# A change to a kernel

A Trainium2 kernel in Tile. Each change is traced through the code before it is run; then its result is given, and at the end why.

## The inputs

From the reference program:

~~~python
D_MODEL = 2048
BATCH = 1
SEQ = 256
DEPTH = 2
GRID_W = 64
CTX_LEN = 256
N_MIXERS = 3
EXPAND = 2
D_BRANCH = EXPAND * D_MODEL
FNET_GROUPS = 16
FNET_GROUP_DIM = D_BRANCH // FNET_GROUPS
ATTN_HEAD_DIM = 64
ATTN_Q_HEADS = D_BRANCH // ATTN_HEAD_DIM
ATTN_KV_HEADS = 8
ATTN_GROUP = ATTN_Q_HEADS // ATTN_KV_HEADS
WINDOW = 128
ATTN_BLOCK = 128
ROPE_BASE = 10000.0
GMLP_CHUNK = 128
GMLP_GROUPS = 16
GMLP_GROUP_DIM = D_BRANCH // GMLP_GROUPS
EPS = 1e-6
NEG_INF = -1e30
kernel_name = 'hybrid_fnet_swa_gmlp_prefix_dit'
_drawn_inputs = setup_inputs
def setup_inputs(seed: int = 0) -> dict:
    key = jax.random.key(seed)
    ks = jax.random.split(key, 18)
    n_of = [len(range(m, DEPTH, N_MIXERS)) for m in range(N_MIXERS)]
    kvw2 = 2 * ATTN_KV_HEADS * ATTN_HEAD_DIM
    def nrm(k, shape, s):
        return jax.random.normal(k, shape, jnp.float32) * s
    return {
        'x': nrm(ks[0], (BATCH, SEQ, D_MODEL), 1.0),
        'c': nrm(ks[1], (BATCH, D_MODEL), 1.0),
        'ctx': nrm(ks[2], (BATCH, CTX_LEN, D_MODEL), 1.0),
        'c_ctx': nrm(ks[3], (D_MODEL,), 1.0),
        'norm_g': 1.0 + nrm(ks[4], (DEPTH, D_MODEL), 0.02),
        'ada_w': nrm(ks[5], (DEPTH, D_MODEL, 3 * D_MODEL), 0.5 * D_MODEL ** -0.5),
        'ada_b': nrm(ks[6], (DEPTH, 3 * D_MODEL), 0.02),
        'w_out': nrm(ks[7], (DEPTH, D_BRANCH, D_MODEL), D_BRANCH ** -0.5),
        'fnet_w_in': nrm(ks[8], (n_of[0], D_MODEL, 2 * D_BRANCH), D_MODEL ** -0.5),
        'fnet_w_mix': nrm(ks[9], (n_of[0], FNET_GROUPS, FNET_GROUP_DIM, FNET_GROUP_DIM), FNET_GROUP_DIM ** -0.5),
        'attn_w_in': nrm(ks[10], (n_of[1], D_MODEL, 2 * D_BRANCH + kvw2), D_MODEL ** -0.5),
        'attn_sink': nrm(ks[11], (n_of[1], ATTN_Q_HEADS), 0.5),
        'gmlp_w_in': nrm(ks[12], (n_of[2], D_MODEL, 3 * D_BRANCH), D_MODEL ** -0.5),
        'gmlp_w_s': nrm(ks[13], (n_of[2], GMLP_GROUPS, GMLP_CHUNK, GMLP_CHUNK), GMLP_CHUNK ** -0.5),
        'gmlp_b_s': 1.0 + nrm(ks[14], (n_of[2], GMLP_GROUPS, GMLP_CHUNK), 0.02),
        'gmlp_ln_g': 1.0 + nrm(ks[15], (n_of[2], D_BRANCH), 0.02),
        'gmlp_ln_b': nrm(ks[16], (n_of[2], D_BRANCH), 0.02),
        'final_g': 1.0 + nrm(ks[17], (D_MODEL,), 0.02),
    }
def setup_inputs(seed=0):
    import zlib
    import numpy as np
    out = dict(_drawn_inputs(seed))
    spreads = {}
    factors = {'ctx': 4.084, 'norm_g': 8.0, 'ada_b': 4.499, 'attn_sink': 8.0, 'final_g': 2.823}
    for name, (base, spread) in spreads.items():
        noise = np.random.default_rng([zlib.crc32(name.encode()), seed]).standard_normal(out[name].shape)
        drawn = base * np.exp(spread * noise) if base else spread * noise
        out[name] = __import__('jax').numpy.asarray(drawn.astype(out[name].dtype))
    for name, factor in factors.items():
        out[name] = (out[name] * factor).astype(out[name].dtype)
    return out
~~~

## The kernel

This version passes the check below. Parts that the changes do not touch are left out, as marked.

~~~python
from contextlib import ExitStack, nullcontext
import numpy as np
import concourse.bass as bass
import concourse.tile as tile
from concourse import mybir
from concourse._compat import with_exitstack
from concourse.masks import make_identity
F32 = mybir.dt.float32
F32R = mybir.dt.float32r
AF = mybir.ActivationFunctionType
ALU = mybir.AluOpType
AX = mybir.AxisListType
P = 128
D = 2048
KT = D // P
DB = 4096
NB = DB // P
N = 256
G = 16
GD = 256
NE = 6
EPS = 1e-6
@with_exitstack
def tile_dit(ctx: ExitStack, tc: tile.TileContext, a: dict, out: bass.AP):
    nc = tc.nc
    V, S, PE, GP = nc.vector, nc.scalar, nc.tensor, nc.gpsimd
    const = ctx.enter_context(tc.tile_pool(name="const", bufs=1))
    rawp = ctx.enter_context(tc.tile_pool(name="raw", bufs=3))
    wsp = ctx.enter_context(tc.tile_pool(name="ws", bufs=6))
    actp = ctx.enter_context(tc.tile_pool(name="act", bufs=34))
    pp = ctx.enter_context(tc.tile_pool(name="ps", bufs=8, space=bass.MemoryType.PSUM))
    dram = ctx.enter_context(tc.tile_pool(name="dram", bufs=1, space=bass.MemoryType.DRAM))
    def psum():
        return pp.tile([P, 512], F32, tag="ps", name="ps")
    def raw(src, q=None):
        t = rawp.tile([P, D], F32, tag="raw", name="raw")
        n = src.shape[-1]
        last_dma[0] = (q or nc.sync).dma_start(t[:, :n], src).ins
        return t
    last_dma = [None]
    def act(dt=F32):
        return actp.tile([P, 512], dt, tag="act", name="act")
    def cload(name, shape, q=None, pool=const):
        t = pool.tile(shape, F32, tag=name, name=name)
        (q or nc.gpsimd).dma_start(t, a[name])
        return t
    def split(h, l, src):
        S.copy(h, src)
        V.tensor_tensor(l, src, h.bitcast(F32), op=ALU.subtract)
    def half_split(t, i):
        h = wsp.tile([P, 1024], F32R, tag="ws", name="wh")
        l = wsp.tile([P, 1024], F32R, tag="ws", name="wl")
        split(h, l, t[:, i * 1024 : (i + 1) * 1024])
        return h, l
    def ws_split(t):
        return [half_split(t, i) for i in range(2)]
    def mm3(o, wh, wl, xh, xl, start, stop):
        PE.matmul(o, wh, xh, start=start, stop=False)
        PE.matmul(o, wh, xl, start=False, stop=False)
        PE.matmul(o, wl, xh, start=False, stop=stop)
    def rsqrt(pool, src, w, tag):
        v = pool.tile([P, w], F32, tag=tag + "v", name=tag + "v")
        t = pool.tile([P, w], F32, tag=tag + "s", name=tag + "s")
        r = pool.tile([P, w], F32, tag=tag + "r", name=tag + "r")
        V.tensor_scalar(v, src, 1.0 / D, EPS, op0=ALU.mult, op1=ALU.add)
        GP.tensor_tensor(r, v, mhalf[:, 0:w], op=ALU.pow)
        V.tensor_tensor(t, r, r, op=ALU.mult)
        V.scalar_tensor_tensor(t, t, -0.5, v, op0=ALU.mult, op1=ALU.mult)
        V.scalar_tensor_tensor(r, t, 1.5, r, op0=ALU.add, op1=ALU.mult)
        return r
    ident = const.tile([P, P], F32, name="ident")
    make_identity(nc, ident)
    ones = const.tile([P, 1], F32, name="ones")
    GP.memset(ones, 1.0)
    mhalf = const.tile([P, 4], F32, name="mhalf")
    GP.memset(mhalf, -0.5)
    def bcast_rows(r4, dst):
        o = psum()
        for t in range(4):
            PE.matmul(o[:, t * P : (t + 1) * P], r4[:, t : t + 1].broadcast_to([P, P]), ident, start=True, stop=True)
        S.copy(dst, o)
    gs0 = const.tile([P, KT, 2], F32, name="gs0")
    sh0 = const.tile([P, KT, 2], F32, name="sh0")
    gt0 = const.tile([P, KT, 2], F32, name="gt0")
    gs1 = const.tile([P, KT, 2], F32, name="gs1")
    sh1 = const.tile([P, KT, 2], F32, name="sh1")
    gt1 = const.tile([P, KT, 1], F32, name="gt1")
    cc = cload("cc", [P, KT, 2], nc.sync)
    adab = cload("adab", [P, 2, 3, KT, 2], nc.scalar)
    ng = cload("ng", [P, 2, KT, 2], nc.scalar)
    S.activation(cc, cc, AF.Silu)
    c32 = const.tile([P, KT, 32], F32, name="c32")
    GP.memset(c32, 0.0)
    V.tensor_copy(c32[:, :, 0:2], cc)
    sel = const.tile([P, 2], F32, name="sel")
    V.tensor_reduce(sel, ident.rearrange("p (c s) -> p s c", s=32)[:, 0:2, :], axis=AX.X, op=ALU.add)
    def load_uh(g, kh, ld=raw):
        v = ld(a["wu"][g, kh])[:, : 8 * 2 * 127].rearrange("p (k s c) -> p k s c", k=8, s=2)
        m = wsp.tile([P, 8, 127], F32, tag="ws", name="wm")
        GP.tensor_tensor(m, v[:, :, 0, :], v[:, :, 1, :], op=ALU.subtract)
        V.tensor_tensor(v[:, :, 0, :], v[:, :, 0, :], v[:, :, 1, :], op=ALU.add)
        return v[:, :, 0, :], m
    def split_uh(v, m, nms=("m", "p")):
        fl = {}
        for nm, t in [(nm, {"m": m, "p": v}[nm]) for nm in nms]:
            l = wfp.tile([P, 8, 127], F32R, tag="wf", name=f"w{nm}l")
            h = wfp.tile([P, 8, 127], F32R, tag="wf", name=f"w{nm}h")
            split(h, l, t)
            fl[nm] = (h, l)
        return fl
    def load_u(g):
        return [split_uh(*f) for f in [load_uh(g, kh) for kh in range(2)]]
    lay0 = ctx.enter_context(ExitStack())
    adap = lay0.enter_context(tc.tile_pool(name="ada", bufs=1))
    r_bc = adap.tile([P, 512], F32, name="r_bc")
    hx = []
    rawx = [[None, None] for _ in range(8)]
    us = ctx.enter_context(ExitStack())
    sta = ctx.enter_context(ExitStack())
    sx = sta.enter_context(tc.tile_pool(name="sx", reuse_waits="tile", bufs=1))
    zd = [dram.tile([P, 512], F32, name=f"zd{b}") for b in range(NE)]
    wu0 = []
    with tc.tile_pool(name="st", reuse_waits="tile", bufs=1, side="right") as st:
        xn = [[act() for _ in range(4)] for _ in range(4)]
        dm = sx.tile([P, 2, N], F32, name="dm")
        for s in range(2):
            for c in range(4):
                for t in (2 * s, 2 * s + 1):
                    nc.sync.dma_start(xn[t][c], a["x2"][t * P : (t + 1) * P, c * 512 : (c + 1) * 512])
            if s == 0:
                nc.sync.dma_start(dm, a["dmat"])
        ss = st.tile([P, 4, 4], F32, name="ss")
        rr = st.tile([P, 4], F32, name="rr")
        f0 = st.tile([P, KT, 2], F32, name="f0")
        sh16 = st.tile([P, KT, 2], F32, name="sh16")
        cnt = [0]
        def raw_st(src, nb=0):
            cnt[0] += 1
            if cnt[0] % 5 < 3:
                t = rawp.tile([P, D], F32, tag="raw", name="raw")
            else:
                t = st.tile([P, D], F32, tag="raw2", name="raw2", bufs=2)
            if nb:
                nc.sync.dma_start(t[:, : nb * 512].rearrange("p (b c) -> p b c", b=nb), src)
            else:
                nc.sync.dma_start(t[:, : src.shape[-1]], src)
            return t
        def ext(dt=F32):
            return st.tile([P, 512], dt, tag="ext", name="ext", bufs=16)
        dd = []
        rend = [None]
        def norm(s):
            for c in range(4):
                t = 2 * s
                dump = wsp.tile([P, 512], F32, tag="ws", name="dump")
                S.activation(dump, xn[t][c], AF.Square, accum_out=ss[:, t, c : c + 1])
                dump = wsp.tile([P, 512], F32, tag="ws", name="dump")
                V.tensor_tensor_reduce(dump, xn[t + 1][c], xn[t + 1][c], 1.0, 0.0, ALU.mult, ALU.add, ss[:, t + 1, c : c + 1])
            q = slice(2 * s, 2 * s + 2)
            s2 = st.tile([P, 2], F32, name=f"s2{s}")
            with tc.issue_after(rend[0]) if s else nullcontext():
                V.tensor_reduce(s2, ss[:, q, :], axis=AX.X, op=ALU.add)
            r = rsqrt(st, s2, 2, f"r{s}")
            dh = sx.tile([P, 2, N], F32R, name=f"dh{s}")
            dl = sx.tile([P, 2, N], F32R, name=f"dl{s}")
            for tt in range(2):
                S.activation(dh[:, tt], dm[:, tt], AF.Copy, scale=r[:, tt : tt + 1])
                V.scalar_tensor_tensor(dl[:, tt], dm[:, tt], r[:, tt : tt + 1], dh[:, tt].bitcast(F32), op0=ALU.mult, op1=ALU.subtract)
            rend[0] = V.tensor_copy(rr[:, q], r).ins
            dd.append((dh, dl))
        def xsplit(s, c):
            xh = sx.tile([P, 2, 512], F32R, tag="xh", name="xh", bufs=2)
            xl = sx.tile([P, 2, 512], F32R, tag="xl", name="xl", bufs=2)
            for tt in range(2):
                split(xh[:, tt], xl[:, tt], xn[2 * s + tt][c])
            return xh, xl
        def dft(s, c, xs):
            xh, xl = xs
            dh, dl = dd[s]
            for kp in (2 * c, 2 * c + 1):
                o = psum()
                for kk in range(2):
                    for tt in range(2):
                        q = slice((kp % 2) * N + kk * P, (kp % 2) * N + (kk + 1) * P)
                        mm3(o[:, kk * N : (kk + 1) * N], xh[:, tt, q], xl[:, tt, q], dh[:, tt, :], dl[:, tt, :], tt == 0, tt == 1)
                rawx[kp][s] = act()
                S.copy(rawx[kp][s], o)
        xT = [[None, None] for _ in range(8)]
        def turn_x(s, c):
            for kp in (2 * c, 2 * c + 1):
                o = psum()
                for kk in range(2):
                    for tt in range(2):
                        q = slice((kp % 2) * N + kk * P, (kp % 2) * N + (kk + 1) * P)
                        PE.transpose(o[:, kk * N + tt * P : kk * N + (tt + 1) * P], xn[2 * s + tt][c][:, q], ident)
                xT[kp][s] = act()
                if s == 0 and kp % 2:
                    S.copy(xT[kp][s], o)
                else:
                    V.tensor_copy(xT[kp][s], o)
        oa = {}
        def ada(i, which, kg):
            if kg == 0:
                oa[which] = psum()
            t = raw_st(a["awp"][which, i, kg])
            for j in range(4):
                PE.matmul(oa[which][j * 32 : (j + 1) * 32, :], c32[:, kg * 4 + j, :], t[:, j * 512 : (j + 1) * 512], start=kg == 0, stop=kg == 3)
        def rows_of(which):
            rows = st.tile([P, 512], F32, tag="rows", name="rows")
            S.copy(rows, oa.pop(which))
            return rows
        def turn(i, which, rows):
            o2 = psum()
            for j in range(4):
                PE.transpose(o2[:, j * P : (j + 1) * P], rows[:, j * P : (j + 1) * P], ident)
            kq = slice(i * 4, i * 4 + 4)
            dst = gs0 if which else sh0
            mod = st.tile([P, 4, 2], F32, tag="mod", name="mod")
            V.tensor_reduce(mod, o2.rearrange("p (j r c) -> p j c r", j=4, r=4)[:, :, 0:2, :], axis=AX.X, op=ALU.add)
            V.tensor_tensor(dst[:, kq], mod, adab[:, 0, which, kq], op=ALU.add)
            if which:
                V.scalar_tensor_tensor(dst[:, kq], dst[:, kq], 1.0, ng[:, 0, kq], op0=ALU.add, op1=ALU.mult)
            else:
                V.tensor_scalar(sh16[:, kq], dst[:, kq], 16.0, None, op0=ALU.mult)
        zo, zw = [], {}
        def z_load(i):
            wa = raw_st(a["wz0"][i])
            wb = raw_st(a["wz"][0 : NE - 4, :, i * 512 : (i + 1) * 512].rearrange("b p c -> p b c"), NE - 4)
            return wa, wb
        def z_w(i, wa, wb):
            pa = [half_split(wa, j) for j in range(2)]
            pb = []
            for b in range(NE - 4):
                h, l = ext(F32R), ext(F32R)
                split(h, l, wb[:, b * 512 : (b + 1) * 512])
                pb.append((h, l))
            for j in range(4):
                zw[4 * i + j] = [
                    *(tuple(t[:, (j % 2) * 512 + b * P : (j % 2) * 512 + (b + 1) * P] for t in pa[j // 2]) for b in range(4)),
                    *(tuple(t[:, j * P : (j + 1) * P] for t in p) for p in pb),
                ]
        zx = {}
        zl_end = [None]
        def z_x(k):
            h, l = ext(F32R), ext(F32R)
            for s in range(2):
                q = slice(s * N, (s + 1) * N)
                t = xT[k // 2][s][:, (k % 2) * N : (k % 2 + 1) * N]
                V.scalar_tensor_tensor(t, t, gs0[:, k, s : s + 1], r_bc[:, q], op0=ALU.mult, op1=ALU.mult)
                S.activation(h[:, q], t, AF.Identity, bias=sh0[:, k, s : s + 1])
                zl_end[0] = V.scalar_tensor_tensor(l[:, q], t, sh0[:, k, s : s + 1], h[:, q].bitcast(F32), op0=ALU.add, op1=ALU.subtract).ins
            zx[k] = (h, l)
        def z_step(k, bs=range(NE)):
            if not zo:
                zo.extend(psum() for _ in range(NE))
            for b in bs:
                mm3(zo[b], *zw[k][b], *zx[k], k == 0, k == KT - 1)
            if NE - 1 in bs:
                zx.pop(k)
        def hx_prep(k):
            i, kk = k // 2, k % 2
            h, l = act(F32R), act(F32R)
            for s in range(2):
                q = slice(s * N, (s + 1) * N)
                rw = rawx[i][s][:, kk * N : (kk + 1) * N]
                S.activation(h[:, q], rw, AF.Copy, scale=gs0[:, k, s : s + 1])
                V.scalar_tensor_tensor(l[:, q], rw, gs0[:, k, s : s + 1], h[:, q].bitcast(F32), op0=ALU.mult, op1=ALU.subtract)
                V.scalar_tensor_tensor(f0[:, k, s : s + 1], rw[:, 0:1], gs0[:, k, s : s + 1], sh16[:, k, s : s + 1], op0=ALU.mult, op1=ALU.add)
            h, l = (x.rearrange("p (s j) -> p s j", s=2) for x in (h, l))
            V.tensor_copy(h[:, :, 0], f0[:, k, :])
            V.tensor_tensor(l[:, :, 0], f0[:, k, :], h[:, :, 0].bitcast(F32), op=ALU.subtract)
            hx.append((h, l))
        early, late = range(NE // 2), range(NE // 2, NE)
        for c in range(4):
            turn_x(0, c)
        norm(0)
        xs = xsplit(0, 0)
        dft(0, 0, xs)
        xs = xsplit(0, 1)
        dft(0, 1, xs)
        ada(0, 1, 0)
        norm(1)
        xs = xsplit(0, 2)
        dft(0, 2, xs)
        ada(0, 1, 1)
        xs = xsplit(0, 3)
        dft(0, 3, xs)
        for c in range(4):
            turn_x(1, c)
        bcast_rows(rr, r_bc)
        ada(0, 1, 2)
        dft(1, 0, xsplit(1, 0))
        ada(0, 1, 3)
        rows = rows_of(1)
        dft(1, 1, xsplit(1, 1))
        turn(0, 1, rows)
        wr = z_load(0)
        ada(0, 0, 0)
        dft(1, 2, xsplit(1, 2))
        ada(0, 0, 1)
        dft(1, 3, xsplit(1, 3))
        sta.close()
        wfp = us.enter_context(tc.tile_pool(name="wfp", reuse_waits="tile", bufs=8))
        z_w(0, *wr)
        ada(0, 0, 2)
        ada(0, 0, 3)
        turn(0, 0, rows_of(0))
        for i in range(4):
            k = 4 * i
            for j in range(4):
                z_x(k + j)
                if j == 0:
                    with tc.issue_after(zl_end[0]):
                        hx_prep(k)
            if i < 3:
                ada(i + 1, 1, 0)
                ada(i + 1, 1, 1)
            z_step(k)
            hx_prep(k + 1)
            if i < 3:
                ada(i + 1, 1, 2)
                ada(i + 1, 1, 3)
                rows = rows_of(1)
            z_step(k + 1)
            if i < 3:
                turn(i + 1, 1, rows)
                wr = z_load(i + 1)
                ada(i + 1, 0, 0)
                ada(i + 1, 0, 1)
            else:
                wur = [load_uh(0, kh, raw_st) for kh in range(2)]
            hx_prep(k + 2)
            z_step(k + 2)
            if i < 3:
                z_w(i + 1, *wr)
                ada(i + 1, 0, 2)
                ada(i + 1, 0, 3)
                rows = rows_of(0)
            else:
                wu0.extend(split_uh(*w) for w in wur)
            hx_prep(k + 3)
            z_step(k + 3, early)
            if i < 3:
                turn(i + 1, 0, rows)
            z_step(k + 3, late)
        for b in range(NE):
            z = ext()
            S.activation(z, zo[b], AF.Silu)
            nc.gpsimd.dma_start(zd[b], z)
    ua = us.enter_context(tc.tile_pool(name="ua", reuse_waits="tile", bufs=2))
    cst = ua.tile([P, 4, P], F32, name="cst", bufs=1)
    nc.scalar.dma_start(cst, a["cst"])
    ch = ua.tile([P, 4, P], F32R, name="ch", bufs=1)
    cl = ua.tile([P, 4, P], F32R, name="cl", bufs=1)
    split(ch, cl, cst)
    mk = cload("mk", [96, G], nc.scalar, adap)
    wsr = wsp.tile([P, 512], F32, tag="ws", name="wsr")
    nc.scalar.dma_start(wsr, a["wsp"])
    sph, spl = act(F32R), act(F32R)
    split(sph, spl, wsr)
    def load_m(g):
        m = ua.tile([P, 2, GD], F32, tag="m", name="m", bufs=1)
        nc.scalar.dma_start(m, a["wm"][g])
        mt = wsp.tile([P, 2, GD], F32, tag="ws", name="mt")
        lr = ua.tile([P, 2, GD], F32R, tag="ml", name="ml")
        mh = ua.tile([P, 2, GD], F32R, tag="mh", name="mh")
        V.tensor_tensor(mt[:, 0], m[:, 0], m[:, 1], op=ALU.add)
        V.tensor_tensor(mt[:, 1], m[:, 0], m[:, 1], op=ALU.subtract)
        split(mh, lr, mt)
        o = psum()
        mm3(o[:, 0:GD], ch[:, 0, :], cl[:, 0, :], mh[:, 0, :], lr[:, 0, :], True, False)
        PE.matmul(o[:, 0:GD], ch[:, 2, :], mh[:, 1, :], start=False, stop=False)
        PE.matmul(o[:, 0:GD], ch[:, 2, :], lr[:, 1, :], start=False, stop=True)
        mm3(o[:, GD : 2 * GD], ch[:, 1, :], cl[:, 1, :], mh[:, 1, :], lr[:, 1, :], True, True)
        o2 = psum()
        PE.matmul(o2[0:96, 0:GD], ch[:, 3, 0:96], mh[:, 0, :], start=True, stop=False)
        PE.matmul(o2[0:96, 0:GD], ch[:, 3, 0:96], lr[:, 0, :], start=False, stop=True)
        pqh = ua.tile([P, 512], F32R, tag="pqh", name="pqh")
        pql = ua.tile([P, 512], F32R, tag="pql", name="pql")
        split(pqh, pql, o)
        sp = ua.tile([96, GD], F32R, tag="sp", name="sp")
        S.activation(sp, o2[0:96, 0:GD], AF.Copy, scale=mk[:, g : g + 1])
        V.scalar_tensor_tensor(sp[64:96, :], o2[64:96, 0:GD], mk[64:96, g : g + 1], sp[64:96, :].bitcast(F32), op0=ALU.mult, op1=ALU.subtract)
        return pqh, pql, sp
    parts = (("m", 128, 256), ("p", 0, 130))
    fd = [dram.tile([P, 512], F32, name=f"fd{b}") for b in range(NB)]
    up = us.enter_context(tc.tile_pool(name="up", reuse_waits="tile", bufs=2))
    asp = up.tile([96, 2, 130], F32R, name="asp", bufs=1)
    for g in range(G):
        w = load_u(g) if g else wu0
        if g == 0:
            am = []
            for i in range(2):
                mh = up.tile([P, 2, P], F32R, name=f"mh{i}", bufs=1)
                ml = up.tile([P, 2, P], F32R, name=f"ml{i}", bufs=1)
                for z in (mh, ml):
                    for s in range(2):
                        S.activation(z[:, s], ident, AF.Copy, scale=0.0)
                am.append((mh, ml))
        if g:
            pqh, pql, sp = load_m(g)
        oa = {}
        def part(xs, ks=range(KT)):
            for nm, c0, c1 in xs:
                if nm not in oa:
                    oa[nm] = psum()[0:127, 0 : 2 * (c1 - c0)].rearrange("p (s j) -> p s j", s=2)
            for k in ks:
                for nm, c0, c1 in xs:
                    wh, wl = w[k // 8][nm]
                    h, l = hx[k]
                    mm3(oa[nm], wh[:, k % 8, :], wl[:, k % 8, :], h[:, :, c0:c1], l[:, :, c0:c1], k == 0, k == KT - 1)
        if g < G - 1:
            part(parts[:1])
# ... lines 414 to 416 left out
        if g == 0:
            osp = psum()[0:32, 0:260].rearrange("p (s j) -> p s j", s=2)
            for k in range(KT):
                h, l = hx[k]
                q = slice(k * 32, (k + 1) * 32)
                mm3(osp, sph[:, q], spl[:, q], h[:, :, 0:130], l[:, :, 0:130], k == 0, k == KT - 1)
            S.copy(asp[0:32], osp)
            S.copy(asp[64:96], osp)
            V.tensor_tensor(asp[32:64], osp, asp[0:32].bitcast(F32), op=ALU.subtract)
            pqh, pql, sp = load_m(0)
        mh, ml = am[g % 2]
        split(mh[0:127, :, 1:128], ml[0:127, :, 1:128], oa["m"][:, :, 1:128])
        if g < G - 1:
            if g:
                mix()
            part(parts[1:])
        ph = up.tile([127, 2, 130], F32R, tag="aph", name="aph")
        pl = up.tile([127, 2, 130], F32R, tag="apl", name="apl")
        split(ph, pl, oa["p"])
        def mix(g=g, mh=mh, ml=ml, ph=ph, pl=pl, pqh=pqh, pql=pql, sp=sp):
            for db in range(2):
                q = slice(db * P, (db + 1) * P)
                q2 = slice(GD + db * P, GD + (db + 1) * P)
                gs_ = psum()
                gv = gs_[:, 0:256].rearrange("p (s j) -> p s j", s=2)
                mm3(gv, pqh[0:127, q2], pql[0:127, q2], mh[0:127], ml[0:127], True, True)
                gc = psum()
                gcv = gc[:, 0:260].rearrange("p (s j) -> p s j", s=2)
                PE.matmul(gcv, sp[:, q], asp, start=True, stop=False)
                mm3(gcv, pqh[0:127, q], pql[0:127, q], ph, pl, False, True)
                gsb = up.tile([P, 2, P], F32, tag="gsb", name="gsb")
                S.copy(gsb, gv)
                ft = up.tile([P, 2, N], F32, tag="ft", name="ft")
                V.tensor_tensor(ft[:, :, 0:128], gcv[:, :, 0:128], gsb, op=ALU.subtract)
                V.tensor_tensor(ft[:, :, 129:256], gcv[:, :, 1:128], gsb[:, :, 1:128], op=ALU.add)
                S.copy(ft[:, :, 128:129], gcv[:, :, 128:129])
                (nc.gpsimd if g < G - 1 else nc.scalar).dma_start(fd[g * 2 + db], ft.rearrange("p s j -> p (s j)"))
        if g == G - 1:
            mix()
    us.close()
    def ada_done(i):
        layer, which, dst = ((0, 2, gt0), (1, 1, gs1), (1, 0, sh1), (1, 2, gt1))[i]
        ns = dst.shape[-1]
        V.tensor_tensor(dst, acc[:, i, 0, :, 0:ns], acc[:, i, 1, :, 0:ns], op=ALU.add)
        V.tensor_tensor(dst, dst, adab[:, layer, which, :, 0:ns], op=ALU.add)
        if (layer, which) == (1, 1):
            V.scalar_tensor_tensor(dst, dst, 1.0, ng[:, 1], op0=ALU.add, op1=ALU.mult)
    def ada_jobs():
        for pieces in ((0,), (1, 2, 3)):
            for kh in range(2):
                cb = adat.tile([P, 2, 1024], F32, tag="cb", name="cb")
                with tc.issue_after(hs_end[2]):
                    nc.gpsimd.dma_start(cb, a["crow"][:, kh].broadcast_to([P, 2, 1024]))
                with tc.issue_after(hs_end[1]):
                    S.activation(cb, cb, AF.Silu)
                for i in pieces:
                    for fg in range(8):
                        w = raw(a["adw"][i, kh, fg])
                        for f in range(2):
                            wf = w[:, f * 1024 : (f + 1) * 1024]
                            for s in range(2 if i < 3 else 1):
                                V.tensor_tensor_reduce(junk if s == 0 and i < 3 else wf, wf, cb[:, s], 1.0, 0.0, ALU.mult, ALU.add, acc[:, i, kh, fg * 2 + f, s : s + 1])
                        if kh == 1 and fg == 7:
                            ada_done(i)
                        yield
# ... lines 482 to 484 left out
    adat = lay0.enter_context(tc.tile_pool(name="adat", bufs=1))
    junk = adat.tile([P, 1024], F32, name="junk")
    acc = adat.tile([P, 4, 2, KT, 2], F32, name="acc")
    with tc.tile_pool(name="yp", reuse_waits="tile", bufs=32) as ypool:
        ys = []
        for b in range(NB):
            y = ypool.tile([P, 512], F32, tag="y", name="y")
            ys.append(y)
        hs = []
        hs_end = [None] * 3
        def make_hs(k):
            xt = act()
            hs_end[2] = nc.gpsimd.dma_start(xt, a["xT"][:, k, :]).ins
            h, l = act(F32R), act(F32R)
            for s in range(2):
                q = slice(s * N, (s + 1) * N)
                t = xt[:, q]
                V.scalar_tensor_tensor(t, t, gs0[:, k, s : s + 1], r_bc[:, q], op0=ALU.mult, op1=ALU.mult)
                hs_end[1] = S.activation(h[:, q], t, AF.Identity, bias=sh0[:, k, s : s + 1]).ins
                hs_end[0] = V.scalar_tensor_tensor(l[:, q], t, sh0[:, k, s : s + 1], h[:, q].bitcast(F32), op0=ALU.add, op1=ALU.subtract).ins
            hs.append((h, l))
        with tc.tile_pool(name="zp", reuse_waits="tile", bufs=2) as zp:
            def z_out(b, o):
                y = ys[b]
                z = zp.tile([P, 512], F32, tag="z", name="z")
                S.activation(z, o, AF.Silu)
                V.tensor_tensor(y, y, z, op=ALU.mult)
                if b >= NE + 4:
                    with tc.issue_after(hs_end[0]) if b < NE + 8 else nullcontext():
                        for _ in range(2 if b % 4 == 2 else 1):
                            next(ada)
            o4 = [psum() for _ in range(4)]
            for kg in range(4):
                wr = rawp.tile([P, D], F32, tag="raw", name="raw")
                last_dma[0] = nc.sync.dma_start(wr.rearrange("p (b c) -> p b c", b=4), a["wz"][NE - 4 : NE, :, kg * 512 : (kg + 1) * 512].rearrange("b p c -> p b c")).ins
                w = []
                for i in range(2):
                    make_hs(kg * 4 + i * 2)
                    with tc.issue_after(hs_end[0]) if kg else nullcontext(), tc.issue_after(hs_end[1]) if kg else nullcontext():
                        w.append(half_split(wr, i))
                    make_hs(kg * 4 + i * 2 + 1)
                for j in range(4):
                    k = kg * 4 + j
                    for b in range(4):
                        wh, wl = w[b // 2]
                        q = slice((b % 2) * 512 + j * P, (b % 2) * 512 + (j + 1) * P)
                        mm3(o4[b], wh[:, q], wl[:, q], hs[k][0], hs[k][1], k == 0, k == KT - 1)
            for b in range(NE + 4):
                with tc.issue_after(last_dma[0]):
                    nc.sync.dma_start(ys[b], fd[b])
            for b in range(4):
                z_out(NE + b, o4[b])
            for b in range(NE):
                z = zp.tile([P, 512], F32, tag="z", name="z")
                with tc.issue_after(last_dma[0]):
                    nc.sync.dma_start(z, zd[b])
                V.tensor_tensor(ys[b], ys[b], z, op=ALU.mult)
            for b in range(NE + 4, NB):
                w = ws_split(raw(a["wz"][b - 4]))
                with tc.issue_after(last_dma[0]):
                    nc.sync.dma_start(ys[b], fd[b])
                o = psum()
                for k in range(KT):
                    wh, wl = w[k // 8]
                    q = slice((k % 8) * P, (k % 8 + 1) * P)
                    mm3(o, wh[:, q], wl[:, q], hs[k][0], hs[k][1], k == 0, k == KT - 1)
                z_out(b, o)
        x1, sqs = [], []
        yy = {}
        def y_split0(i):
            for j in range(2):
                h, l = act(F32R), act(F32R)
                split(h, l, ys[i % 16 * 2 + j])
                yy[i, j] = (h, l)
        def evac0(k, o):
            t = xin.pop(0)
            for s in range(2):
                q = slice(s * N, (s + 1) * N)
                V.scalar_tensor_tensor(t[:, q], o[:, q], gt0[:, k, s : s + 1], t[:, q], op0=ALU.mult, op1=ALU.add)
            x1.append(t)
            t2 = act()
            S.activation(t2, t, AF.Square)
            if 0 < k < 15:
                V.tensor_tensor(sqs[0], sqs[0], t2, op=ALU.add)
            else:
                sqs.append(t2)
        xin = []
        ada_rate = {2: 2, 5: 2, 8: 2, 11: 2, 15: 0, 16: 0, 19: 2, 22: 2, 25: 2, 28: 2, 30: 0, 31: 0}
        y_split0(0)
        for i in range(32):
            sw, kg = i // 16, i % 16
            if kg == 0:
                o = [psum() for _ in range(8)]
            w = ws_split(raw(a["wo0"][sw, kg]))
            if i < 31:
                y_split0(i + 1)
            if kg >= 12:
                for k in range(sw * 8 + (kg - 12) * 2, sw * 8 + (kg - 12) * 2 + 2):
                    t = act()
                    nc.gpsimd.dma_start(t, a["xT"][:, k, :])
                    xin.append(t)
# ... lines 586 to 593 left out
    x1d = dram.tile([2, P, D], F32, name="x1d")
    gated = dram.tile([1, D], F32, name="gated")
    def x1_turn(tb, c):
        o = psum()
        for j in range(4):
            PE.transpose(o[:, j * P : (j + 1) * P], x1[c * 4 + j][:, tb * P : (tb + 1) * P], ident)
        t = act()
        S.copy(t, o)
        nc.scalar.dma_start(x1d[tb, :, c * 512 : (c + 1) * 512], t)
    o = psum()
    PE.transpose(o[0:KT, 0:P], gt1.rearrange("p k s -> p (k s)"), ident)
    gr = const.tile([KT, P], F32, name="gr")
# ... lines 606 to 620 left out
    l1c = ctx.enter_context(tc.tile_pool(name="l1c", reuse_waits="tile", bufs=1))
# ... lines 622 to 624 left out
    nsink = l1c.tile([P, 64], F32, name="nsink")
    V.tensor_scalar(nsink, sink, -1.0, None, op0=ALU.mult)
    def roped(dst, src, tb, pool, tag="rt", eng=V):
        t2 = pool.tile([P, 512], F32, tag=tag, name="rt")
        sv = src.rearrange("p (h d) -> p h d", d=64)
        eng.tensor_tensor(dst.rearrange("p (h d) -> p h d", d=64), sv, rope[:, 0, tb, :].unsqueeze(1).broadcast_to([P, 8, 64]), op=ALU.mult)
        s4 = src.rearrange("p (h a t i) -> p h a t i", a=2, t=2, i=16)
        t4 = t2.rearrange("p (h a t i) -> p h a t i", a=2, t=2, i=16)
        sn = rope[:, 1, tb, :].rearrange("p (a t i) -> p a t i", a=2, t=2)
        for t in range(2):
            eng.tensor_tensor(t4[:, :, :, t, :], s4[:, :, :, 1 - t, :], sn[:, :, t, :].unsqueeze(1).broadcast_to([P, 8, 2, 16]), op=ALU.mult)
        eng.tensor_tensor(dst, dst, t2, op=ALU.add)
    with tc.tile_pool(name="h1", reuse_waits="tile", bufs=16) as h1p:
# ... lines 638 to 640 left out
        with tc.tile_pool(name="kvp", reuse_waits="tile", bufs=2) as kvp:
            hc1 = []
            for k in range(KT):
                hx = h1p.tile([P, 512], F32R, tag="h1", name="h1")
                hc = kvp.tile([P, 512], F32R, tag="h1c", name="h1c", bufs=16)
                t = kvp.tile([P, 512], F32, tag="ht", name="ht")
# ... lines 647 to 666 left out
            for tb in range(4):
# ... lines 668 to 673 left out
                t = kvp.tile([P, 512], F32, tag="kr", name="kr", bufs=4)
# ... lines 675 to 689 left out
        with tc.tile_pool(name="at", reuse_waits="tile", bufs=2) as at:
            kk, qq, obs, szs = {}, {}, {}, {}
            defer = []
            def w1_next():
                n = kg1[0]
                kg1[0] += 1
                if n % 2 == 0:
                    raw1[0] = raw(a["wo1a"][n // 2])
                return half_split(raw1[0], n % 2)
            def y_split(k):
                if 16 <= k < 20:
                    t = act(F32R)
                else:
                    t = (h1p if k < 16 else fin[0]).tile([P, 512], F32R, tag="h1" if k < 16 else "ys", name="ys", bufs=16)
                split(t[:, 0:N], t[:, N : 2 * N], y1[k // 2][:, (k % 2) * N : (k % 2 + 1) * N])
                yh.append(t)
            def o1_step(k, os_, wh, wl):
                while len(yh) <= min(k + 2, NB - 1) and (len(yh) < 20 or fin):
                    y_split(len(yh))
                for tb in range(2):
                    mm3(os_[tb], yh[k][:, tb * P : (tb + 1) * P], yh[k][:, N + tb * P : N + (tb + 1) * P], wh, wl, k == 0, k == NB - 1)
            slot = [0]
            def prep_kk(hk):
                kkh = at.tile([P, 512], F32R, tag="kkh", name="kkh")
                kkl = at.tile([P, 512], F32R, tag="kkl", name="kkl")
                b = (hk % 2) * 64
                src = kT[hk // 2][b : b + 64, :]
                for c in (0, 64):
                    S.copy(kkh[c : c + 64, :], src)
                for c in (0, 64):
                    GP.tensor_tensor(kkl[c : c + 64, :], src, kkh[b : b + 64, :].bitcast(F32), op=ALU.subtract)
                kk[hk] = (kkh, kkl)
# ... lines 722 to 735 left out
            def q_turn(hk, p2, qr):
# ... lines 737 to 741 left out
                qa = at.tile([P, 512], F32R, tag="qa", name="qa", bufs=4)
                qb = at.tile([P, 512], F32R, tag="qb", name="qb", bufs=4)
# ... lines 744 to 769 left out
            def prep(u):
                kind, n, i, _ = u
                if kind == "o":
                    if i == 1:
                        return None
                    return w1_next()
                src = (kind, n, i // 2)
                if src not in raws1:
                    raws1[src] = raw(a["wq"][n, i // 2] if kind == "q" else a["wz1"][n])
                return half_split(raws1[src], i % 2)
            ready = {}
            def emit_unit():
# ... lines 782 to 809 left out
                else:
# ... lines 811 to 819 left out
                    if i == 1:
                        th = at.tile([P, N], F32, tag="th", name="th", bufs=3)
                        zs = at.tile([P, N], F32, tag="zs", name="zs", bufs=1)
# ... lines 823 to 829 left out
            def emit_y(blk):
                if blk not in szs or (blk, 1) not in obs or blk in ydone:
                    return
                ydone.add(blk)
                if blk % 2 == 0:
                    y1.append(act())
                V.scalar_tensor_tensor(y1[blk // 2][:, (blk % 2) * N : (blk % 2 + 1) * N], obs[blk, 1], 0.5, szs.pop(blk), op0=ALU.mult, op1=ALU.mult)
            def stage_s(i):
# ... lines 838 to 841 left out
                pt = at.tile([P, 2, 512], F32, tag="p", name="p")
                mx = at.tile([P, 2], F32, tag="mx", name="mx")
                sm = at.tile([P, 2], F32, tag="sm", name="sm")
                es = at.tile([P, 2], F32, tag="es", name="es")
# ... lines 846 to 861 left out
            def stage_t(pt):
                res = []
                for kp in range(2):
# ... lines 865 to 869 left out
                    ph = at.tile([P, 512], F32R, tag="ph", name="ph")
                    pl = at.tile([P, 512], F32R, tag="pl", name="pl")
# ... lines 872 to 874 left out
            def stage_o(i, pts):
# ... lines 876 to 883 left out
                if hh == 0:
                    obs[blk, 0] = at.tile([P, N], F32, tag="ob", name="ob", bufs=4)
                ob = obs[blk, 0]
                t = at.tile([64, N], F32, tag="ot", name="ot", bufs=1)
# ... lines 888 to 897 left out
            def filler():
                j = slot[0]
                slot[0] += 1
                emit_unit()
                if defer and defer[0][0] + 2 < j:
                    defer.pop(0)[1]()
# ... lines 904 to 916 left out
        with tc.tile_pool(name="fin", reuse_waits="tile", bufs=1) as fp:
            fin.append(fp)
            gbc = fp.tile([P, D], F32, name="gbc")
# ... lines 920 to 925 left out
            fg = fp.tile([P, D], F32, name="fg")
            nc.gpsimd.dma_start(fg, a["fg"].broadcast_to([P, D]))
            ss = fp.tile([P, 9], F32, name="ss")
            def evac(tb, cb, o, c0=0, c1=512, col=None):
                col = tb * 4 + cb if col is None else col
                q, qx = slice(cb * 512 + c0, cb * 512 + c1), slice(c0, c1)
                t, x = act()[:, 0 : c1 - c0], x2[tb][cb][:, qx]
                V.tensor_tensor(t, o[:, qx], gbc[:, q], op=ALU.mult)
                V.tensor_tensor(x, x, t, op=ALU.add)
                S.activation(t, x, AF.Square, accum_out=ss[:, col : col + 1])
                if cb < 3:
                    GP.tensor_tensor(x, x, fg[:, q], op=ALU.mult)
# ... lines 938 to 956 left out
            o = [psum() for _ in range(2)]
            def step(k, tb, wh, wl, q=slice(0, 512)):
                mm3(o[tb][:, q], yh[k][:, tb * P : (tb + 1) * P], yh[k][:, N + tb * P : N + (tb + 1) * P], wh[:, q], wl[:, q], k == 0, k == NB - 1)
            def finish(tb):
                s2 = fp.tile([P, 1], F32, tag="s2", name="s2", bufs=2)
# ... lines 962 to 1000 left out
def _perm():
    j = np.arange(N)
    return np.where(j <= 128, j, 384 - j)
# ... lines 1004 to 1008 left out
    dm = np.where(j[None, :] <= 128, np.cos(ang * ((n[:, None] * j[None, :]) % N)), np.sin(ang * ((n[:, None] * (j[None, :] - 128)) % N))) / 16.0
# ... lines 1010 to 1077 left out
_OUT = (N, D)
def kernel(**inputs):
    import concourse.bacc as bacc
    from concourse.bass_utils import run_bass_kernel_spmd
    inputs = {k: np.asarray(v) for k, v in inputs.items()}
    arrays = _layout(inputs)
    nc = bacc.Bacc("TRN2", target_bir_lowering=False, num_devices=1)
    aps = {k: nc.dram_tensor(f"in_{k}", v.shape, F32, kind="ExternalInput").ap() for k, v in arrays.items()}
    out = nc.dram_tensor("out_0", _OUT, F32, kind="ExternalOutput").ap()
    with tile.TileContext(nc, schedule_with_timeline_sim=True) as tc:
        tile_dit(tc, aps, out)
    r = run_bass_kernel_spmd(nc, [{f"in_{k}": v for k, v in arrays.items()}], core_ids=[0])
    return r.results[0]["out_0"][np.argsort(_perm())][None]
~~~

## The check

Each version is built for the chip and then run in the instruction-level simulator with its race detector on. The run must end, and the outputs must be finite and agree with the reference within bounds. A version can fail by a data race, a semaphore race, a deadlock, NaN or inf, wrong values, a read of memory that it has not written, or a refusal by the build. The simulator fills memory that was never written with NaN and refuses most reads of bytes that still belong to an earlier tile. Tile gives a tile its slot at its first write; tiles of one tag take their slots in the order in which the code first writes them, while other ready work may be reordered; a deadlock over slots is found when the kernel is built.

## Change 1, to the kernel above

~~~diff
--- before.py
+++ after.py
@@ -97,7 +97,7 @@
     def load_uh(g, kh, ld=raw):
         v = ld(a["wu"][g, kh])[:, : 8 * 2 * 127].rearrange("p (k s c) -> p k s c", k=8, s=2)
         m = wsp.tile([P, 8, 127], F32, tag="ws", name="wm")
-        GP.tensor_tensor(m, v[:, :, 0, :], v[:, :, 1, :], op=ALU.subtract)
+        V.tensor_tensor(m, v[:, :, 0, :], v[:, :, 1, :], op=ALU.subtract)
         V.tensor_tensor(v[:, :, 0, :], v[:, :, 0, :], v[:, :, 1, :], op=ALU.add)
         return v[:, :, 0, :], m
     def split_uh(v, m, nms=("m", "p")):
@@ -121,15 +121,8 @@
     zd = [dram.tile([P, 512], F32, name=f"zd{b}") for b in range(NE)]
     wu0 = []
     with tc.tile_pool(name="st", reuse_waits="tile", bufs=1, side="right") as st:
-        xn = [[act() for _ in range(4)] for _ in range(4)]
         dm = sx.tile([P, 2, N], F32, name="dm")
-        for s in range(2):
-            for c in range(4):
-                for t in (2 * s, 2 * s + 1):
-                    nc.sync.dma_start(xn[t][c], a["x2"][t * P : (t + 1) * P, c * 512 : (c + 1) * 512])
-            if s == 0:
-                nc.sync.dma_start(dm, a["dmat"])
-        ss = st.tile([P, 4, 4], F32, name="ss")
+        ss = st.tile([P, 4, 2], F32, name="ss")
         rr = st.tile([P, 4], F32, name="rr")
         f0 = st.tile([P, KT, 2], F32, name="f0")
         sh16 = st.tile([P, KT, 2], F32, name="sh16")
@@ -149,13 +142,20 @@
             return st.tile([P, 512], dt, tag="ext", name="ext", bufs=16)
         dd = []
         rend = [None]
+        xn = []
+        for t in range(4):
+            xn.append(raw_st(a["x2"][t * P : (t + 1) * P]))
+            if t == 1:
+                nc.sync.dma_start(dm, a["dmat"])
+        def square(t):
+            for c, f in enumerate((S, V)):
+                dump = wsp.tile([P, 1024], F32, tag="ws", name="dump")
+                x = xn[t][:, c * 1024 : (c + 1) * 1024]
+                if f is S:
+                    S.activation(dump, x, AF.Square, accum_out=ss[:, t, c : c + 1])
+                else:
+                    V.tensor_tensor_reduce(dump, x, x, 1.0, 0.0, ALU.mult, ALU.add, ss[:, t, c : c + 1])
         def norm(s):
-            for c in range(4):
-                t = 2 * s
-                dump = wsp.tile([P, 512], F32, tag="ws", name="dump")
-                S.activation(dump, xn[t][c], AF.Square, accum_out=ss[:, t, c : c + 1])
-                dump = wsp.tile([P, 512], F32, tag="ws", name="dump")
-                V.tensor_tensor_reduce(dump, xn[t + 1][c], xn[t + 1][c], 1.0, 0.0, ALU.mult, ALU.add, ss[:, t + 1, c : c + 1])
             q = slice(2 * s, 2 * s + 2)
             s2 = st.tile([P, 2], F32, name=f"s2{s}")
             with tc.issue_after(rend[0]) if s else nullcontext():
@@ -168,43 +168,44 @@
                 V.scalar_tensor_tensor(dl[:, tt], dm[:, tt], r[:, tt : tt + 1], dh[:, tt].bitcast(F32), op0=ALU.mult, op1=ALU.subtract)
             rend[0] = V.tensor_copy(rr[:, q], r).ins
             dd.append((dh, dl))
-        def xsplit(s, c):
-            xh = sx.tile([P, 2, 512], F32R, tag="xh", name="xh", bufs=2)
-            xl = sx.tile([P, 2, 512], F32R, tag="xl", name="xl", bufs=2)
-            for tt in range(2):
-                split(xh[:, tt], xl[:, tt], xn[2 * s + tt][c])
-            return xh, xl
-        def dft(s, c, xs):
-            xh, xl = xs
+        xs = {}
+        def xsplit(t, c):
+            h, l = act(F32R), act(F32R)
+            split(h, l, xn[t][:, c * 512 : (c + 1) * 512])
+            xs[t, c] = (h, l)
+        def dft(s, c):
+            xv = [xs.pop((2 * s + tt, c)) for tt in range(2)]
             dh, dl = dd[s]
             for kp in (2 * c, 2 * c + 1):
                 o = psum()
                 for kk in range(2):
                     for tt in range(2):
                         q = slice((kp % 2) * N + kk * P, (kp % 2) * N + (kk + 1) * P)
-                        mm3(o[:, kk * N : (kk + 1) * N], xh[:, tt, q], xl[:, tt, q], dh[:, tt, :], dl[:, tt, :], tt == 0, tt == 1)
+                        mm3(o[:, kk * N : (kk + 1) * N], xv[tt][0][:, q], xv[tt][1][:, q], dh[:, tt, :], dl[:, tt, :], tt == 0, tt == 1)
                 rawx[kp][s] = act()
                 S.copy(rawx[kp][s], o)
         xT = [[None, None] for _ in range(8)]
-        def turn_x(s, c):
-            for kp in (2 * c, 2 * c + 1):
-                o = psum()
-                for kk in range(2):
-                    for tt in range(2):
-                        q = slice((kp % 2) * N + kk * P, (kp % 2) * N + (kk + 1) * P)
-                        PE.transpose(o[:, kk * N + tt * P : kk * N + (tt + 1) * P], xn[2 * s + tt][c][:, q], ident)
-                xT[kp][s] = act()
-                if s == 0 and kp % 2:
-                    S.copy(xT[kp][s], o)
-                else:
-                    V.tensor_copy(xT[kp][s], o)
+        def turn_x(s):
+            o = [psum() for _ in range(8)]
+            for tt in range(2):
+                for kp in range(8):
+                    for kk in range(2):
+                        PE.transpose(o[kp][:, kk * N + tt * P : kk * N + (tt + 1) * P], xn[2 * s + tt][:, (2 * kp + kk) * P : (2 * kp + kk + 1) * P], ident)
+            return o
+        def copy_x(s, kp, o):
+            xT[kp][s] = act()
+            if kp % 2:
+                S.copy(xT[kp][s], o)
+            else:
+                V.tensor_copy(xT[kp][s], o)
         oa = {}
+        ada_end = [None]
         def ada(i, which, kg):
             if kg == 0:
                 oa[which] = psum()
             t = raw_st(a["awp"][which, i, kg])
             for j in range(4):
-                PE.matmul(oa[which][j * 32 : (j + 1) * 32, :], c32[:, kg * 4 + j, :], t[:, j * 512 : (j + 1) * 512], start=kg == 0, stop=kg == 3)
+                ada_end[0] = PE.matmul(oa[which][j * 32 : (j + 1) * 32, :], c32[:, kg * 4 + j, :], t[:, j * 512 : (j + 1) * 512], start=kg == 0, stop=kg == 3).ins
         def rows_of(which):
             rows = st.tile([P, 512], F32, tag="rows", name="rows")
             S.copy(rows, oa.pop(which))
@@ -271,34 +272,49 @@
             V.tensor_tensor(l[:, :, 0], f0[:, k, :], h[:, :, 0].bitcast(F32), op=ALU.subtract)
             hx.append((h, l))
         early, late = range(NE // 2), range(NE // 2, NE)
-        for c in range(4):
-            turn_x(0, c)
+        square(0)
+        xsplit(0, 0)
+        xsplit(0, 1)
+        ox = turn_x(0)
+        square(1)
         norm(0)
-        xs = xsplit(0, 0)
-        dft(0, 0, xs)
-        xs = xsplit(0, 1)
-        dft(0, 1, xs)
+        xsplit(1, 0)
+        for kp in range(8):
+            copy_x(0, kp, ox[kp])
+        xsplit(1, 1)
+        dft(0, 0)
+        for c in (2, 3):
+            xsplit(0, c)
+            xsplit(1, c)
+        square(2)
+        square(3)
+        dft(0, 1)
         ada(0, 1, 0)
         norm(1)
-        xs = xsplit(0, 2)
-        dft(0, 2, xs)
+        dft(0, 2)
+        for c in range(2):
+            for t in (2, 3):
+                xsplit(t, c)
+        ox = turn_x(1)
         ada(0, 1, 1)
-        xs = xsplit(0, 3)
-        dft(0, 3, xs)
-        for c in range(4):
-            turn_x(1, c)
+        dft(0, 3)
+        for kp in range(8):
+            copy_x(1, kp, ox[kp])
         bcast_rows(rr, r_bc)
         ada(0, 1, 2)
-        dft(1, 0, xsplit(1, 0))
+        dft(1, 0)
+        for c in (2, 3):
+            for t in (2, 3):
+                xsplit(t, c)
         ada(0, 1, 3)
         rows = rows_of(1)
-        dft(1, 1, xsplit(1, 1))
+        dft(1, 1)
         turn(0, 1, rows)
         wr = z_load(0)
         ada(0, 0, 0)
-        dft(1, 2, xsplit(1, 2))
+        dft(1, 2)
         ada(0, 0, 1)
-        dft(1, 3, xsplit(1, 3))
+        dft(1, 3)
         sta.close()
         wfp = us.enter_context(tc.tile_pool(name="wfp", reuse_waits="tile", bufs=8))
         z_w(0, *wr)
@@ -336,13 +352,16 @@
                 ada(i + 1, 0, 2)
                 ada(i + 1, 0, 3)
                 rows = rows_of(0)
+                behind = tc.issue_after(ada_end[0])
             else:
+                behind = nullcontext()
                 wu0.extend(split_uh(*w) for w in wur)
             hx_prep(k + 3)
-            z_step(k + 3, early)
-            if i < 3:
-                turn(i + 1, 0, rows)
-            z_step(k + 3, late)
+            with behind:
+                z_step(k + 3, early)
+                if i < 3:
+                    turn(i + 1, 0, rows)
+                z_step(k + 3, late)
         for b in range(NE):
             z = ext()
             S.activation(z, zo[b], AF.Silu)
~~~

### Trace

1. The hunks in order.
 - `load_uh`: the subtract into `m` (tag `ws`) moves from `GP` to `V`.
 - Input load: the 16 `act` tiles of `xn` go; `xn` becomes four `[P, D]` tiles from `raw_st` (tags `raw`, 3 slots, and `raw2`, 2 slots). `ss` shrinks to `[P, 4, 2]`.
 - `square(t)`: two halves of 1024 columns, dumps in `ws`; `norm` keeps the rest.
 - `xsplit`/`dft`: the `xh`/`xl` tags of `sx` go; the splits now take two `act` tiles (34 slots) per (t, c).
 - `turn_x(s)`: takes 8 `ps` tiles at once (8 slots), `tt` outermost; `copy_x` evacuates each into an `act` tile.
 - `ada_end` records the last `ada` matmul.
 - The opening sequence is reordered.
 - The last `z_step` of each `i` is wrapped in `behind`.

2. `load_uh`. `V.tensor_tensor(m, v[:, :, 0, :], v[:, :, 1, :], op=ALU.subtract)` has two SBUF inputs, both starting at partition 0. The following add overwrites `v[:, :, 0, :]` in program order, a WAR that Tile tracks. Legal; closed.

3. `raw_st` counts. `cnt[0] % 5 < 3` picks `raw`. xn[0] and xn[1] have counts 1, 2 (`raw`); xn[2], xn[3] have 3, 4 (`raw2`). `ada(0,1,0)` is 5 (`raw`, third slot). `ada(0,1,1)` is 6 and takes xn[0]'s slot; `ada(0,1,2)` is 7 and takes xn[1]'s; `ada(0,1,3)` is 8, tag `raw2`, and takes xn[2]'s; `wa` is 9 and takes xn[3]'s. Is every reader of the old tile emitted first? For xn[0] and xn[1], `square`, `xsplit(·, 0..3)` and `turn_x(0)` precede `ada(0, 1, 1)`. For xn[2], the last readers are `turn_x(1)` and the `xsplit(t, c)` loop just before `ada(0, 1, 3)`. Emission order is sound. The fact kept: `ada(0,1,3)` cannot load until all of `turn_x(1)`'s `tt = 0` transposes have read xn[2].

4. `square`. `ss[:, t, c : c + 1]` is written for t = 0..3, c = 0, 1, which is all 8 columns. `norm(0)` reads rows 0:2 after `square(0)` and `square(1)`; `norm(1)` reads 2:4 after `square(2)`, `square(3)`. The reduce yields `[P, 2]`. Nothing unwritten is read.

5. `turn_x(0)` and PSUM. In the written order it takes 8 `ps` slots before any copy, since `o[kp]` is complete only after `tt = 1`. No printed `psum()` call comes earlier, so all 8 are free. `copy_x(0, 0)` follows, in `act` order, only `xsplit(0,0)`, `xsplit(0,1)` and `xsplit(1,0)`, none of which uses PSUM. It proceeds, and `dft(0, 0)` gets its slots afterwards. Closed.

6. `act` counts, with each `xsplit` taking 2. After `xsplit(1,1)`: 8 for xT and 8 for splits, 16. `dft(0,0)`: +2, −4, 14. Four splits: 22. `dft(0,1)`: 20 after release. `dft(0,2)`: 18. Four splits of t = 2, 3: 26. `dft(0,3)`: 24 after release. `copy_x(1, ·)`: 32. `dft(1,0)`: peak 34, then 30. The next four splits would reach 38. Is this a slot deadlock? `xsplit(2,3)` waits for the four `act` tiles of the t = 2, 3 splits of c = 1, freed by the matmuls of `dft(1, 1)`, which write PSUM and need no `act` tile before their evacuation. Those matmuls can be scheduled while the split waits. Then `rawx[2][1]` waits for `dft(1, 2)`'s matmuls, and `rawx[6][1]` for `dft(1, 3)`'s. PSUM held meanwhile is two tiles of `dft(1,1)`, `oa[0]`, a passing `o2` and two of `dft(1,2)`: 6 of 8. This place closes by itself, if reached.

7. `turn_x(1)` and PSUM. In order of first writes, the `ps` tiles are: 8 of `turn_x(0)`, 2 of `dft(0,0)`, 2 of `dft(0,1)`, `oa[1]` from `ada(0, 1, 0)`, 2 of `dft(0,2)`, 8 of `turn_x(1)`, 2 of `dft(0,3)`. `oa[1]` accumulates with `start=kg == 0, stop=kg == 3` and is freed only by `S.copy(rows, oa.pop(which))` in `rows = rows_of(1)`. At `turn_x(1)`, `oa[1]` therefore holds one of the eight slots, and o[0]..o[6] can take seven. Where does o[7] get its slot?

8. First possibility: a copy frees o[0]. The `tt = 1` transposes of o[0] do not depend on o[7] and may be scheduled ahead of it. Then `copy_x(1, 0, ox[0])` writes `xT[0][1] = act()`. The printed order is `ada(0, 1, 1)`, `dft(0, 3)`, then `copy_x(1, kp, ox[kp])`. In the `act` tag, rawx[6][0] and rawx[7][0] are thus first written before xT[0][1]. Tiles of one tag are first written in code order, so the copy waits for `S.copy(rawx[kp][s], o)` of `dft(0, 3)`, although `act` has free slots. That copy needs `dft(0,3)`'s matmuls to have written their `ps` tiles, which come after o[7] in the `ps` tag. So o[7] waits for o[0]'s copy, which waits for rawx[6][0], which waits for a `ps` tile behind o[7]. This is a cycle.

9. Second possibility: `oa[1]` is freed. That needs `ada(0, 1, 3)`, whose tile takes xn[2]'s `raw2` slot (step 3). xn[2] is still to be read by the `tt = 0` transpose into o[7], so this path also returns to o[7]. The other `raw2` slot holds xn[3], which o[7]'s `tt = 1` transposes read. Third possibility: another `ps` tile is freed. The two of `dft(0,2)` are evacuated into rawx[4][0] and rawx[5][0], which is already counted in the seven free slots. No source remains.

10. Is the order in step 7 avoidable by reordering? `oa[1]` is first written before `dft(0,2)`'s and `turn_x(1)`'s tiles in code order, so it cannot be put later. The old code evacuated each `psum()` of `turn_x` within its own `kp` pass and finished `dft(0, 3, xs)` first, so it never needed eight at once beside `oa[1]`.

11. Remaining places. `behind = tc.issue_after(ada_end[0])` puts the PE work of `z_step(k + 3)` and `turn` behind the last matmul of `ada(i + 1, 0, 3)`. That matmul depends on `raw` slots and on `z_w(i + 1)`, whose `ws` need is 4 beside 2 left after `z_step(k + 1)`, i.e. 6; nothing there needs `z_step(k + 3)`. No cycle. The pools shrink or stay, so there is no space question.

12. Weighing. The engines, shapes and first writes of steps 2 to 5 close, the `act` oversubscription of step 6 resolves, and step 11 adds none. The eight `ps` tiles of `turn_x(1)` beside the held `oa[1]` have no way out by step 8 or step 9, whatever the schedule, given first writes in code order. The forecast is a slot deadlock found when the kernel is built.

Verdict before the run: it deadlocks (chance of passing: 6 in 100).

### Result

The version deadlocked.

~~~text
DeadlockException: Deadlock detected!
Tile raw2_530 (needed by I-531, InstDMACopy from kernel.py::139) is waiting for a slot of tag 'raw2' (without tag= or offset=, a tile's tag is its name) of pool 'st' (bufs=2); all of that tag's slots are held by raw2_125, raw2_127.
Tile ps_387 (needed by I-402, InstMatmult from kernel.py::193) is waiting for a slot of tag 'ps' (without tag= or offset=, a tile's tag is its name) of pool 'ps' (bufs=8); all of that tag's slots are held by ps_310, ps_380, ps_381, ps_382, ps_383, ps_384, ps_385, ps_386.
Tile raw_746 (needed by I-747, InstDMACopy from kernel.py::139) is waiting for a slot of tag 'raw' (without tag= or offset=, a tile's tag is its name) of pool 'raw' (bufs=3); all of that tag's slots are held by raw_582, raw_618, raw_740.
If the tiles on a line above must be live at the same time, raise bufs= for their tag or give some of them another tag.
  line 1106, in kernel: with tile.TileContext(nc, schedule_with_timeline_sim=True) as tc:
~~~

## Trying a fix

Steps 7 to 9 found this. `ps_310` is `oa[1]`, `ps_380` to `ps_386` are `o[0]` to `o[6]`, and `ps_387` is `o[7]`. On the `raw2` line, `raw2_125` and `raw2_127` are `xn[2]` and `xn[3]`; `raw2_530` is the tile of `ada(0, 1, 3)`. Smaller `turn_x(1)` groups suffice.

~~~diff
--- before.py
+++ after.py
@@ -186,8 +186,8 @@
                 S.copy(rawx[kp][s], o)
         xT = [[None, None] for _ in range(8)]
-        def turn_x(s):
-            o = [psum() for _ in range(8)]
+        def turn_x(s, ks=range(8)):
+            o = {kp: psum() for kp in ks}
             for tt in range(2):
-                for kp in range(8):
+                for kp in ks:
                     for kk in range(2):
                         PE.transpose(o[kp][:, kk * N + tt * P : kk * N + (tt + 1) * P], xn[2 * s + tt][:, (2 * kp + kk) * P : (2 * kp + kk + 1) * P], ident)
@@ -296,9 +296,12 @@
             for t in (2, 3):
                 xsplit(t, c)
-        ox = turn_x(1)
+        ox = turn_x(1, range(4))
         ada(0, 1, 1)
         dft(0, 3)
-        for kp in range(8):
-            copy_x(1, kp, ox[kp])
+        for ks in (range(4), range(4, 8)):
+            if ks[0]:
+                ox = turn_x(1, ks)
+            for kp in ks:
+                copy_x(1, kp, ox[kp])
         bcast_rows(rr, r_bc)
         ada(0, 1, 2)
~~~

`oa[1]`, four transposed tiles and the two of `dft(0, 3)` need seven of eight `ps` slots, so its evacuation and the first four copies can run. The second group reuses their slots and is still written before `ada(0, 1, 3)`. The `act` counts stay at 32 before `dft(1, 0)` and 34 at its peak. The remaining risk is a hidden wait at the oversubscribed `act` splits or behind `ada_end`; counts of `ps`, `raw2`, `ws` and `ext` show none. Chance of passing: 88 in 100.

The patched version passed the check.

The run confirms that groups of four remove the slot cycle, and that no second deadlock waited at the `act` splits or behind `ada_end`; the patched version was not run on a chip. The patch cures the fault for the check. It gives up the eight-wide batch of `turn_x(1)`: the transposes for kp 4 to 7 no longer precede `dft(0, 3)`. `turn_x(0)` keeps eight tiles, and no other printed place needs mending.

## Why change 1 failed

The rule that decides the case comes from the check's description: tiles of one tag get their slots in the order in which the code first writes them. A free `act` slot therefore cannot let `xT[0][1]` pass `rawx[6][0]`, and no `ps` tile of `dft(0, 3)` can pass o[7].

Before the change, `turn_x` asked for one `psum()` per `kp` and copied it out within the same pass. `turn_x(1, c)` also stood after `dft(0, 3, xs)`, so an open `oa[1]` left room.

On a chip. The build stops while the instructions are being ordered, so no program exists and nothing reaches a chip.

The trace in hindsight. The deciding steps 7 to 9 hold. The failing run settles the held `ps` slots of step 7 and the `raw2` path of step 9. Step 8's `act` path is not in the message, which prints no `act` wait; it rests on the code-order rule. The `act` peak of 34 and the later demand of 38 in step 6 recount correctly. The failing build could not settle steps 6 and 11; the patched version keeps the splits and `behind` and passes.

To carry over. When a change batches PSUM tiles before evacuating them, count the accumulators still open beside the batch. Then follow, in code order per tag, what each evacuation and each accumulator's closing load must wait for.
